# A change to a kernel

A Trainium2 kernel in Tile. Each change is traced through the code before it is run; then its result is given, and at the end why.

## The inputs

From the reference program:

~~~python
D_MODEL = 2048
BATCH = 1
SEQ = 256
DEPTH = 1
MIX_WIDTH = D_MODEL
ATTN_WIDTH = MIX_WIDTH // 2
CONV_WIDTH = MIX_WIDTH - ATTN_WIDTH
DIFF_HEAD_DIM = 64
DIFF_V_DIM = 2 * DIFF_HEAD_DIM
N_DIFF_HEADS = ATTN_WIDTH // DIFF_V_DIM
IN_COLS = 3 * ATTN_WIDTH + 2 * CONV_WIDTH
CONV_KERNEL = 31
D_FF = 5632
ROPE_THETA = 10000.0
Q_BLOCK = 128
RMS_EPS = 1e-6
LN_EPS = 1e-5
FFN_RESIDUAL_WEIGHT = 0.5
N_MOD = 9
POS_OFFSET_MAX = 1024
kernel_name = 'hybrid_diffattn_conformer_macaron_block'
_drawn_inputs = setup_inputs
def setup_inputs(seed: int = 0) -> dict:
    key = jax.random.key(seed)
    ks = jax.random.split(key, 32)
    f32 = jnp.float32
    D, F, L = D_MODEL, D_FF, DEPTH
    def nrm(k, shape, s):
        return jax.random.normal(k, shape, f32) * s
    gate_offset = jnp.repeat(jnp.tile(jnp.array([0.0, 0.0, 1.0], f32), 3), D)
    positions = (jnp.arange(SEQ, dtype=jnp.int32)[None, :]
                 + jax.random.randint(ks[2], (BATCH, 1), 0, POS_OFFSET_MAX, dtype=jnp.int32))
    return {
        'x': nrm(ks[0], (BATCH, SEQ, D), 1.0),
        'c': nrm(ks[1], (BATCH, D), 1.0),
        'positions': positions,
        'w_ada': nrm(ks[3], (L, D, N_MOD * D), 0.1 * D ** -0.5),
        'b_ada': nrm(ks[4], (L, N_MOD * D), 0.02) + gate_offset,
        'ffn1_norm': 1.0 + nrm(ks[5], (L, D), 0.02),
        'ffn1_w_gu': nrm(ks[6], (L, D, 2 * F), D ** -0.5),
        'ffn1_w_down': nrm(ks[7], (L, F, D), F ** -0.5),
        'mix_norm': 1.0 + nrm(ks[8], (L, D), 0.02),
        'w_in': nrm(ks[9], (L, D, IN_COLS), D ** -0.5),
        'q_norm': 1.0 + nrm(ks[10], (L, DIFF_HEAD_DIM), 0.02),
        'k_norm': 1.0 + nrm(ks[11], (L, DIFF_HEAD_DIM), 0.02),
        'lambda_q1': nrm(ks[12], (L, DIFF_HEAD_DIM), 0.1),
        'lambda_k1': nrm(ks[13], (L, DIFF_HEAD_DIM), 0.1),
        'lambda_q2': nrm(ks[14], (L, DIFF_HEAD_DIM), 0.1),
        'lambda_k2': nrm(ks[15], (L, DIFF_HEAD_DIM), 0.1),
        'subln': 1.0 + nrm(ks[16], (L, DIFF_V_DIM), 0.02),
        'conv_w': nrm(ks[17], (L, CONV_KERNEL, CONV_WIDTH), CONV_KERNEL ** -0.5),
        'conv_b': nrm(ks[18], (L, CONV_WIDTH), 0.02),
        'conv_ln_g': 1.0 + nrm(ks[19], (L, CONV_WIDTH), 0.02),
        'conv_ln_b': nrm(ks[20], (L, CONV_WIDTH), 0.02),
        'w_out': nrm(ks[21], (L, MIX_WIDTH, D), MIX_WIDTH ** -0.5),
        'ffn2_norm': 1.0 + nrm(ks[22], (L, D), 0.02),
        'ffn2_w_gu': nrm(ks[23], (L, D, 2 * F), D ** -0.5),
        'ffn2_w_down': nrm(ks[24], (L, F, D), F ** -0.5),
    }
def setup_inputs(seed=0):
    import zlib
    import numpy as np
    out = dict(_drawn_inputs(seed))
    spreads = {}
    factors = {'ffn1_norm': 5.569,
     'mix_norm': 3.45,
     'q_norm': 6.116,
     'k_norm': 6.576,
     'lambda_q2': 200.0,
     'subln': 155.055,
     'conv_b': 14.206,
     'conv_ln_g': 179.092,
     'conv_ln_b': 186.564,
     'ffn2_norm': 29.802,
     'lambda_q1': 3.284}
    for name, (base, spread) in spreads.items():
        noise = np.random.default_rng([zlib.crc32(name.encode()), seed]).standard_normal(out[name].shape)
        drawn = base * np.exp(spread * noise) if base else spread * noise
        out[name] = __import__('jax').numpy.asarray(drawn.astype(out[name].dtype))
    for name, factor in factors.items():
        out[name] = (out[name] * factor).astype(out[name].dtype)
    return out
~~~

## The kernel

This version passes the check below. Parts that the changes do not touch are left out, as marked.

~~~python
from collections import deque
from contextlib import ExitStack
import numpy as np
import concourse.bass as bass
import concourse.tile as tile
from concourse import mybir
from concourse._compat import with_exitstack
F32 = mybir.dt.float32
F32R = mybir.dt.float32r
BF16 = mybir.dt.bfloat16
I32 = mybir.dt.int32
AF = mybir.ActivationFunctionType
ALU = mybir.AluOpType
AX = mybir.AxisListType
P = 128
D = 2048
S = 256
NT = 2
KT = 16
F = 5632
NCH = 22
NFT = 44
# ... lines 23 to 28 stand in the diff
NEG = -1e30
_COLS = {}
def _cols():
    pos = 0
    for name, n in (("bada", 144), ("n1", 16), ("nm", 16), ("n2", 16), ("convw", 8 * CK), ("convb", 8),
                    ("lng", 8), ("lnb", 8), ("subln", 1), ("qn", DH), ("kn", DH), ("lam", 4 * DH),
                    ("inv", 32), ("ident", P), ("mask", P)):
        _COLS[name] = (pos, n)
        pos += n
    return pos
NCOLS = _cols()
@with_exitstack
def block_kernel(ctx: ExitStack, tc: tile.TileContext, x_in, c_in, pos_in, w_ada, small, w_gu1, w_dn1,
                 w_in, w_out, w_gu2, w_dn2, out):
    nc = tc.nc
    const = ctx.enter_context(tc.tile_pool(name="const", bufs=1))
    blkp = ctx.enter_context(tc.tile_pool(name="blkp", bufs=34))
    rawp = ctx.enter_context(tc.tile_pool(name="rawp", bufs=4))
    whp = ctx.enter_context(tc.tile_pool(name="whp", bufs=3))
    wlp = ctx.enter_context(tc.tile_pool(name="wlp", bufs=3))
    tmpp = ctx.enter_context(tc.tile_pool(name="tmpp", bufs=6))
    smp = ctx.enter_context(tc.tile_pool(name="smp", bufs=8))
    accp = ctx.enter_context(tc.tile_pool(name="accp", bufs=6, space=bass.MemoryType.PSUM))
    tpp = ctx.enter_context(tc.tile_pool(name="tpp", bufs=2, space=bass.MemoryType.PSUM))
    uid = [0]
    def nm(s):
        uid[0] += 1
        return f"{s}_{uid[0]}"
    def blk(shape, dtype=F32):
        return blkp.tile(shape, dtype, tag="blk", name=nm("blk"))
    def tmp(shape, dtype=F32):
        return tmpp.tile(shape, dtype, tag="tmp", name=nm("tmp"))
    def sm(shape, tag="sm"):
        return smp.tile(shape, F32, tag=tag, name=nm(tag))
    def acc_tile(shape=(P, 512)):
        return accp.tile(list(shape), F32, tag="acc", name=nm("acc"))
# ... lines 65 to 76 stand in the diff
    ident = col("ident")
    identb = const.tile([P, P], BF16, name="identb")
    nc.vector.tensor_copy(out=identb, in_=ident)
    maskb = const.tile([P, P], BF16, name="maskb")
    nc.vector.tensor_copy(out=maskb, in_=col("mask"))
    half = const.tile([P, 8], F32, name="half")
    nc.gpsimd.memset(half, -0.5)
    def rstd_of(ss, n, count, eps):
        nc.vector.tensor_scalar(out=ss, in0=ss, scalar1=1.0 / count, scalar2=eps, op0=ALU.mult, op1=ALU.add)
        nc.gpsimd.tensor_tensor(out=ss, in0=ss, in1=half[:, :n], op=ALU.pow)
    bg = deque()
    def fill(n):
        while n > 0 and bg:
            bg.popleft()()
            n -= 1
    def drain():
        while bg:
            bg.popleft()()
    ada_cols = {}
    def ada(j):
# ... lines 97 to 99 left out
        raw = rawp.tile([P, D], F32, tag="raw", name=nm("raw"))
        nc.sync.dma_start(out=raw, in_=w_ada[j])
        nc.vector.tensor_tensor_reduce(out=raw, in0=raw, in1=c_bc, scale=1.0, scalar=0.0, op0=ALU.mult,
                                       op1=ALU.add, accum_out=ada_cols[g][:, j % 8:j % 8 + 1])
        if j % 8 == 7:
            p0 = _COLS["bada"][0]
            nc.vector.tensor_add(out=ada_cols[g], in0=ada_cols[g], in1=cst[:, p0 + 8 * g:p0 + 8 * g + 8])
    ada_next = [0]
    credit = [0.0]
    def ada_until(j):
        while ada_next[0] < j:
            ada(ada_next[0])
            ada_next[0] += 1
    def ada_share(r, limit):
        credit[0] += r
        while credit[0] >= 1.0:
            credit[0] -= 1.0
            if ada_next[0] < limit:
                ada(ada_next[0])
                ada_next[0] += 1
    mods = {}
    def modulation(base, kb, norm):
        key = (base, kb)
        if key not in mods:
            a = ada_cols[(base + 8 * kb) // 8].rearrange("p (k two) -> p two k", two=2)
            G = const.tile([P, 4], F32, name=f"G{base}_{kb}")
            nc.vector.scalar_tensor_tensor(out=G, in0=a[:, 0, :], scalar=1.0, in1=col(norm)[:, 4 * kb:4 * kb + 4],
                                           op0=ALU.add, op1=ALU.mult)
            SH = const.tile([P, 4], F32, name=f"SH{base}_{kb}")
            nc.vector.tensor_copy(out=SH, in_=a[:, 1, :])
            mods[key] = (G, SH)
        return mods[key]
    def gate(base, scale):
        res = []
        for pr in range(2):
            b = blk([P, 2, 512])
            for i in range(2):
                n = 2 * pr + i
                tp = tp_tile((P, 4, P))
                for j in range(4):
                    g = base + 4 * n + j
                    nc.tensor.transpose(tp[:, j, :], ada_cols[g // 8][:, g % 8:g % 8 + 1].to_broadcast([P, P]), ident)
# ... lines 142 to 155 stand in the diff
    def mm3(acc, a, w, start, stop):
        ah, al = a
        wh, wl = w
# ... lines 159 to 226 stand in the diff
            tp = tp_tile((P, 2, S))
            for t in range(NT):
                nc.vector.tensor_add(out=p[:, t, :], in0=accs[t], in1=p[:, t, :])
                nc.scalar.activation(out=p[:, t, :256], in_=p[:, t, :256], func=AF.Silu)
                nc.vector.tensor_mul(out=p[:, t, 256:], in0=p[:, t, :256], in1=p[:, t, 256:])
                for i in range(2):
                    nc.tensor.transpose(tp[:, i, t * P:(t + 1) * P], p[:, t, 256 + i * P:256 + (i + 1) * P], ident)
            a = blk([P, 2, 2, S], F32R)
            split_from_psum(tp, a[:, 0], a[:, 1])
            aT[c] = a
        groups = [[0, 1, 2]] + [[c] for c in range(3, NCH)]
        pend = []
# ... lines 239 to 296 stand in the diff
    for t in range(NT):
        nc.vector.tensor_scalar(out=ang[:, t, :], in0=col("inv"), scalar1=pos_f[:, t:t + 1], scalar2=None,
                                op0=ALU.mult)
    trig = tmp([P, 2, NT, 32])
    two_pi = 2.0 * np.pi
    pieces, rest = [], two_pi
    for bits in (5, 13, 21):
        v = float(np.floor(rest * 2.0 ** bits) / 2.0 ** bits)
        pieces.append(v)
        rest -= v
    pieces.append(float(np.float32(rest)))
    magic = 1.5 * 2.0 ** 23
    for i, (quarter, shift) in enumerate(((0.25, np.pi / 2), (0.0, 0.0))):
        kq = tmp([P, NT, 32])
        nc.vector.tensor_scalar(out=kq, in0=ang, scalar1=1.0 / two_pi, scalar2=quarter, op0=ALU.mult, op1=ALU.add)
        nc.vector.tensor_scalar(out=kq, in0=kq, scalar1=magic, scalar2=None, op0=ALU.add)
        nc.vector.tensor_scalar(out=kq, in0=kq, scalar1=-magic, scalar2=None, op0=ALU.add)
        r = trig[:, i]
        src = ang
        for v in pieces:
            nc.vector.scalar_tensor_tensor(out=r, in0=kq, scalar=-v, in1=src, op0=ALU.mult, op1=ALU.add)
            src = r
        if shift:
            nc.vector.tensor_scalar(out=r, in0=r, scalar1=shift, scalar2=None, op0=ALU.add)
# ... lines 321 to 323 left out
    for name, sc in (("qn", 0.125), ("kn", 1.0)):
        g = col(name)
        gc = const.tile([P, NT, DH], F32, name=f"gc_{name}")
        gs = const.tile([P, NT, DH], F32, name=f"gs_{name}")
        for t in range(NT):
            for h2 in range(2):
                o = slice(32 * h2, 32 * h2 + 32)
                r = slice(32 - 32 * h2, 64 - 32 * h2)
                nc.vector.scalar_tensor_tensor(out=gc[:, t, o], in0=trig[:, 0, t, :], scalar=sc, in1=g[:, o],
                                               op0=ALU.mult, op1=ALU.mult)
                nc.vector.scalar_tensor_tensor(out=gs[:, t, o], in0=trig[:, 1, t, :], scalar=sc if h2 else -sc,
                                               in1=g[:, r], op0=ALU.mult, op1=ALU.mult)
        gcs[name] = (gc, gs)
    lam_p = col("lam")
    lsum = const.tile([P, 2], F32, name="lsum")
    for i in range(2):
        lt = tmp([P, DH])
        nc.vector.tensor_tensor_reduce(out=lt, in0=lam_p[:, 2 * i * DH:(2 * i + 1) * DH],
                                       in1=lam_p[:, (2 * i + 1) * DH:(2 * i + 2) * DH], scale=1.0, scalar=0.0,
                                       op0=ALU.mult, op1=ALU.add, accum_out=lsum[:, i:i + 1])
# ... lines 344 to 358 stand in the diff
        ct = 2 * cc + i
        y = ytile[ct // 4][:, ct % 4, :]
        p0 = _COLS["convw"][0] + ct * CK + j
        w = cst[:, p0:p0 + 1]
# ... lines 363 to 369 stand in the diff
        tp = tp_tile((P, 2, S))
        for t in range(NT):
            sg = tmp([P, 256])
            nc.scalar.activation(out=sg, in_=accs[t][:, 256:], func=AF.Sigmoid)
            u = tmp([P, 256])
            nc.vector.tensor_mul(out=u, in0=accs[t][:, :256], in1=sg)
            for i in range(2):
                nc.tensor.transpose(tp[:, i, t * P:(t + 1) * P], u[:, i * P:(i + 1) * P], ident)
        ub = blk([P, 2, S + CK - 1])
        nc.gpsimd.memset(ub[:, :, :CK - 1], 0.0)
        nc.scalar.copy(out=ub[:, :, CK - 1:], in_=tp)
        upad[cc] = ub
# ... lines 382 to 388 stand in the diff
            dst = blk([P, 4, S])
            qT[g] = dst
        else:
            dst = [blk([P, 4, S]) for _ in range(2)]
            nc.gpsimd.memset(dst[0][DH:, :, :], 0.0)
            nc.gpsimd.memset(dst[1][:DH, :, :], 0.0)
            kz[g] = dst
        for t in range(NT):
            a3 = accs[t].rearrange("p (h d) -> p h d", d=DH)
            sq = tmp([P, 8, DH])
            nc.scalar.activation(out=sq, in_=a3, func=AF.Square)
# ... lines 400 to 405 stand in the diff
            for h2 in range(2):
                o = slice(32 * h2, 32 * h2 + 32)
                r = slice(32 - 32 * h2, 64 - 32 * h2)
# ... lines 409 to 415 stand in the diff
                nc.tensor.transpose(tp[:, i, :], Af[:, i * P:(i + 1) * P], ident)
            ts = slice(t * P, (t + 1) * P)
            if name == "q":
                nc.scalar.copy(out=dst[:, :, ts], in_=tp)
            else:
                nc.scalar.copy(out=dst[0][:DH, :, ts], in_=tp[:DH])
                nc.scalar.copy(out=dst[1][DH:, :, ts], in_=tp[DH:])
    def v_chunk(g, accs):
        v = blk([P, NT, 512])
        for t in range(NT):
            nc.scalar.copy(out=v[:, t, :], in_=accs[t])
# ... lines 427 to 433 stand in the diff
            for kb in range(nk):
                o = sc[:, m, kb * P:(kb + 1) * P]
                nc.tensor.matmul(o, qT[g][:, hh_, qb * P:(qb + 1) * P], kz[g][m][:, hh_, kb * P:(kb + 1) * P],
                                 start=True, stop=kb != qb)
                if kb == qb:
# ... lines 439 to 460 stand in the diff
        for kb in range(nk):
            nc.tensor.matmul(av[:, hh_, :], aTs[:, kb, :], vv[g][:, kb, hh_ * P:(hh_ + 1) * P],
                             start=kb == 0, stop=kb == nk - 1)
        if hh_ == 3:
            sq = tmp([P, 4, P])
            nc.scalar.activation(out=sq, in_=av, func=AF.Square)
            rs = sm([P, 4], "rs4")
            nc.vector.tensor_reduce(out=rs, in_=sq, axis=AX.X, op=ALU.add)
            rstd_of(rs, 4, 2 * DH, RMS_EPS)
            on = tmp([P, 4, P])
            nc.vector.tensor_mul(out=on, in0=av, in1=rs.unsqueeze(2).to_broadcast([P, 4, P]))
            tp2 = tp_tile((P, 4, P))
            for i in range(4):
                nc.tensor.transpose(tp2[:, i, :], on[:, i, :], ident)
            if mh[g] is None:
                mh[g], ml[g] = blk([P, 4, S], F32R), blk([P, 4, S], F32R)
            ts = slice(qb * P, (qb + 1) * P)
            hi = mh[g][:, :, ts]
            nc.scalar.activation(out=hi, in_=tp2, func=AF.Identity, scale=sl)
            nc.vector.scalar_tensor_tensor(out=ml[g][:, :, ts], in0=tp2, scalar=sl, in1=hi.bitcast(F32),
                                           op0=ALU.mult, op1=ALU.subtract)
    def conv_ln():
# ... lines 483 to 490 stand in the diff
        for b in range(2):
            nc.vector.tensor_sub(out=ytile[b], in0=ytile[b], in1=mean.unsqueeze(1).to_broadcast([P, 4, S]))
# ... lines 493 to 504 stand in the diff
            for i in range(4):
                nc.scalar.activation(out=ytile[b][:, i, :], in_=ytile[b][:, i, :], func=AF.Silu,
                                     scale=cst[:, g0 + i:g0 + i + 1], bias=cst[:, b0 + i:b0 + i + 1])
# ... lines 508 to 586 stand in the diff
    g = {k: np.asarray(v) for k, v in inputs.items()}
    def cols(v, n):
        return v.reshape(n, P).T
    order = []
    for sh, sc, gt in ((0, 1, 2), (3, 4, 5), (6, 7, 8)):
        for k in range(KT):
            order += [(sc, k), (sh, k)]
        order += [(gt, k) for k in range(KT)]
    rows = [m * KT + k for m, k in order]
    w_ada = g["w_ada"][0].T.reshape(144, P, D)[rows]
    b_ada = g["b_ada"][0].reshape(144, P)[rows].T
    def rep(v):
        return np.broadcast_to(v.reshape(1, -1), (P, v.size))
    inv = (10000.0 ** (-np.arange(0, DH, 2, dtype=np.float64) / DH)).astype(np.float32)
    mask = np.where(np.arange(P)[None, :] <= np.arange(P)[:, None], 0.0, NEG).astype(np.float32)
    conv_w = g["conv_w"][0].T.reshape(8, P, CK).transpose(1, 0, 2).reshape(P, 8 * CK)
    parts = {
        "bada": b_ada, "n1": cols(g["ffn1_norm"][0], 16), "nm": cols(g["mix_norm"][0], 16),
        "n2": cols(g["ffn2_norm"][0], 16), "convw": conv_w, "convb": cols(g["conv_b"][0], 8),
        "lng": cols(g["conv_ln_g"][0], 8), "lnb": cols(g["conv_ln_b"][0], 8), "subln": cols(g["subln"][0], 1),
        "qn": rep(g["q_norm"][0]), "kn": rep(g["k_norm"][0]),
        "lam": rep(np.concatenate([g["lambda_q1"][0], g["lambda_k1"][0], g["lambda_q2"][0], g["lambda_k2"][0]])),
        "inv": rep(inv), "ident": np.eye(P, dtype=np.float32), "mask": mask,
    }
    small = np.concatenate([parts[n] for n in _COLS], axis=1)
    def tiles(w, cols_list):
        k = w.shape[0]
        w4 = w.reshape(k // 512, 4, P, -1)
        res = np.empty((len(cols_list), k // 512, P, 4, 512), w.dtype)
        for i, cl in enumerate(cols_list):
            o = 0
            for a, b in cl:
                res[i, :, :, :, o:o + b - a] = w4[..., a:b].transpose(0, 2, 1, 3)
                o += b - a
        return res.reshape(len(cols_list), k // 512, P, 2048)
    gu = [[(256 * c, 256 * c + 256), (F + 256 * c, F + 256 * c + 256)] for c in range(NCH)]
    dn = [[(512 * n, 512 * n + 512)] for n in range(4)]
    wi = [[(3072 + 256 * c, 3328 + 256 * c), (4096 + 256 * c, 4352 + 256 * c)] for c in range(4)]
# ... lines 625 to 631 stand in the diff
        "w_gu2": tiles(g["ffn2_w_gu"][0], gu), "w_dn2": tiles(g["ffn2_w_down"][0], dn),
    }
def kernel(**inputs):
    import concourse.bacc as bacc
    from concourse.bass_utils import run_bass_kernel_spmd
    nc = bacc.Bacc("TRN2", target_bir_lowering=False, num_devices=1, dynamic_dma_scratch_size=1024)
    arrays, args = {}, []
    for name, a in _layout(inputs).items():
        arrays[f"in_{name}_dram"] = a
        args.append(nc.dram_tensor(f"in_{name}_dram", a.shape, mybir.dt.from_np(a.dtype), kind="ExternalInput").ap())
    o = nc.dram_tensor("out_0_dram", (S, D), F32, kind="ExternalOutput").ap()
    with tile.TileContext(nc) as tc:
        block_kernel(tc, *args, o)
    r = run_bass_kernel_spmd(nc, [arrays], core_ids=[0])
    return r.results[0]["out_0_dram"].reshape(1, S, D)
~~~

## The check

Each version is built for the chip and then run in the instruction-level simulator with its race detector on. The run must end, and the outputs must be finite and agree with the reference within bounds. A version can fail by a data race, a semaphore race, a deadlock, NaN or inf, wrong values, a read of memory that it has not written, or a refusal by the build. The simulator fills memory that was never written with NaN and refuses most reads of bytes that still belong to an earlier tile. Tile gives a tile its slot at its first write; tiles of one tag take their slots in the order in which the code first writes them, while other ready work may be reordered; a deadlock over slots is found when the kernel is built.

## Change 1, to the kernel above

~~~diff
--- before.py
+++ after.py
@@ -23,6 +23,7 @@
 H = 8
 DH = 64
 CK = 31
+TAPS = 7
 RMS_EPS = 1e-6
 LN_EPS = 1e-5
 LAM_INIT = 0.8 - 0.6 * float(np.exp(-0.3 * 0))
@@ -65,12 +66,20 @@
     def tp_tile(shape=(P, 512)):
         return tpp.tile(list(shape), F32, tag="tp", name=nm("tp"))
     c_bc = const.tile([P, D], F32, name="c_bc")
-    nc.sync.dma_start(out=c_bc, in_=c_in.partition_broadcast(P))
+    c_row = [blk([1, 1024]) for _ in range(2)]
+    ones_r = tmp([1, P])
+    nc.gpsimd.memset(ones_r, 1.0)
+    for i in range(2):
+        nc.sync.dma_start(out=c_row[i], in_=c_in[:, i * 1024:(i + 1) * 1024])
+        for j in range(2):
+            pc = acc_tile()
+            nc.tensor.matmul(pc, ones_r, c_row[i][:, j * 512:(j + 1) * 512], start=True, stop=True)
+            o = (2 * i + j) * 512
+            nc.scalar.activation(out=c_bc[:, o:o + 512], in_=pc, func=AF.Silu)
     cst = const.tile([P, NCOLS], F32, name="cst")
     nc.scalar.dma_start(out=cst, in_=small)
     pos_i = const.tile([P, NT], I32, name="pos_i")
     nc.scalar.dma_start(out=pos_i, in_=pos_in)
-    nc.scalar.activation(out=c_bc, in_=c_bc, func=AF.Silu)
     def col(name):
         p0, n = _COLS[name]
         return cst[:, p0:p0 + n]
@@ -142,14 +151,14 @@
                 nc.scalar.mul(out=b[:, i, :], in_=tp.rearrange("p a b -> p (a b)"), mul=scale)
                 res.append(b[:, i, :])
         return res
-    def w_tile(src):
+    def w_tile(src, held=False):
         raw = rawp.tile([P, 4, 512], F32, tag="raw", name=nm("raw"))
         nc.sync.dma_start(out=raw, in_=src.rearrange("p (k n) -> p k n", k=4))
         parts = []
         for h in range(2):
-            hi = whp.tile([P, 2, 512], F32R, tag="whi", name=nm("whi"))
+            hi = blk([P, 2, 512], F32R) if held else whp.tile([P, 2, 512], F32R, tag="whi", name=nm("whi"))
             nc.scalar.copy(out=hi, in_=raw[:, 2 * h:2 * h + 2, :])
-            lo = wlp.tile([P, 2, 512], F32R, tag="wlo", name=nm("wlo"))
+            lo = blk([P, 2, 512], F32R) if held else wlp.tile([P, 2, 512], F32R, tag="wlo", name=nm("wlo"))
             nc.vector.tensor_sub(out=lo, in0=raw[:, 2 * h:2 * h + 2, :], in1=hi.bitcast(F32))
             parts.append((hi, lo))
         return lambda j: (parts[j // 2][0][:, j % 2, :], parts[j // 2][1][:, j % 2, :])
@@ -159,68 +168,90 @@
         nc.tensor.matmul(acc, ah, wh, start=start, stop=False)
         nc.tensor.matmul(acc, ah, wl, start=False, stop=False)
         nc.tensor.matmul(acc, al, wh, start=False, stop=stop)
-    def mm_tile(accs, w, act, k0, start, stop, tmajor=False):
-        order = [(t, j) for t in range(NT) for j in range(4)] if tmajor else \
-                [(t, j) for j in range(4) for t in range(NT)]
-        for t, j in order:
-            mm3(accs[t], act(k0 + j, t), w(j), start and j == 0, stop and j == 3)
+    def mm_tile(accs, w, act, k0, start, stop, ts=(0, 1)):
+        for j in range(4):
+            for t in ts:
+                mm3(accs[t], act(k0 + j, t), w(j), start and j == 0, stop and j == 3)
     def split_from_psum(tp, hi, lo):
         nc.scalar.copy(out=hi, in_=tp)
         nc.vector.tensor_sub(out=lo, in0=tp, in1=hi.bitcast(F32))
     x = []
-    ss = sm([P, NT, 4], "ss")
     def square_sum(n, t, dst):
         q = tmp([P, 512])
         nc.scalar.activation(out=q, in_=x[n][:, t, :], func=AF.Square, accum_out=dst[:, t, n:n + 1])
-    def norm_begin(ss_):
-        rs = []
-        for t in range(NT):
+    class Norm:
+        def __init__(self, base, norm, ss_):
+            self.base, self.norm, self.ss = base, norm, ss_
+            self.r = [None] * NT
+            self.hh, self.hl = [None] * 4, [None] * 4
+            self.done = set()
+        def rstd(self, t):
             r = sm([P, 1], "rstd")
-            nc.vector.tensor_reduce(out=r, in_=ss_[:, t, :], axis=AX.X, op=ALU.add)
+            nc.vector.tensor_reduce(out=r, in_=self.ss[:, t, :], axis=AX.X, op=ALU.add)
             rstd_of(r, 1, D, RMS_EPS)
-            rs.append(r)
-        hh = [blk([P, 4, S], F32R) for _ in range(4)]
-        hl = [blk([P, 4, S], F32R) for _ in range(4)]
-        return rs, hh, hl
-    def norm_piece(st, kb, base, norm, ts=(0, 1)):
-        rs, hh, hl = st
-        G, SH = modulation(base, kb, norm)
-        for t in ts:
+            self.r[t] = r
+        def piece(self, kb, t, fine=False):
+            if (kb, t) in self.done:
+                return
+            self.done.add((kb, t))
+            if self.r[t] is None:
+                self.rstd(t)
+            if self.hh[kb] is None:
+                self.hh[kb], self.hl[kb] = blk([P, 4, S], F32R), blk([P, 4, S], F32R)
+            G, SH = modulation(self.base, kb, self.norm)
             xn = tmp([P, 512])
-            nc.vector.tensor_scalar(out=xn, in0=x[kb][:, t, :], scalar1=rs[t], scalar2=None, op0=ALU.mult)
+            if fine:
+                nc.vector.tensor_scalar(out=xn, in0=x[kb][:, t, :], scalar1=self.r[t], scalar2=None, op0=ALU.mult)
+            else:
+                nc.scalar.activation(out=xn, in_=x[kb][:, t, :], func=AF.Copy, scale=self.r[t])
             tp = tp_tile((P, 4, P))
             for j in range(4):
                 nc.tensor.transpose(tp[:, j, :], xn[:, j * P:(j + 1) * P], ident)
             hf = tmp([P, 4, P])
+            hi = self.hh[kb][:, :, t * P:(t + 1) * P]
+            lo = self.hl[kb][:, :, t * P:(t + 1) * P]
             for j in range(4):
-                nc.vector.tensor_scalar(out=hf[:, j, :], in0=tp[:, j, :], scalar1=G[:, j:j + 1],
-                                        scalar2=SH[:, j:j + 1], op0=ALU.mult, op1=ALU.add)
-            hi = hh[kb][:, :, t * P:(t + 1) * P]
-            nc.scalar.copy(out=hi, in_=hf)
-            nc.vector.tensor_sub(out=hl[kb][:, :, t * P:(t + 1) * P], in0=hf, in1=hi.bitcast(F32))
-    def h_act(st):
-        _, hh, hl = st
-        return lambda k, t: (hh[k // 4][:, k % 4, t * P:(t + 1) * P], hl[k // 4][:, k % 4, t * P:(t + 1) * P])
-    def ffn(st, base, norm, w_gu, w_dn, gate_base, ada_a, ada_b, last):
-        nonlocal ss
-        act = h_act(st)
-        parts = []
-        for c in range(NCH):
+                if fine or j < 2:
+                    nc.vector.tensor_scalar(out=hf[:, j, :], in0=tp[:, j, :], scalar1=G[:, j:j + 1],
+                                            scalar2=SH[:, j:j + 1], op0=ALU.mult, op1=ALU.add)
+                else:
+                    nc.scalar.activation(out=hf[:, j, :], in_=tp[:, j, :], func=AF.Identity, scale=G[:, j:j + 1],
+                                         bias=SH[:, j:j + 1])
+                if fine:
+                    nc.scalar.copy(out=hi[:, j, :], in_=hf[:, j, :])
+                    nc.vector.tensor_sub(out=lo[:, j, :], in0=hf[:, j, :], in1=hi[:, j, :].bitcast(F32))
+            if not fine:
+                nc.scalar.copy(out=hi, in_=hf)
+                nc.vector.tensor_sub(out=lo, in0=hf, in1=hi.bitcast(F32))
+        def act(self, k, t):
+            sl_ = (slice(None), k % 4, slice(t * P, (t + 1) * P))
+            return self.hh[k // 4][sl_], self.hl[k // 4][sl_]
+    HOLD = 3
+    def ffn(st, w_gu, w_dn, gate_base, ada_a, ada_b, nxt):
+        base = st.base
+        act = st.act
+        parts = [None] * NCH
+        def stage_a(c, w, accs, ts):
+            mm_tile(accs, w, act, 0, True, True, ts)
+            if parts[c] is None:
+                parts[c] = blk([P, NT, 512])
+            for t in ts:
+                nc.scalar.copy(out=parts[c][:, t, :], in_=accs[t])
+        def pieces():
+            for kb in range(1, 4):
+                if ada_next[0] >= base + 8 * kb + 8:
+                    for t in range(NT):
+                        st.piece(kb, t)
+        first = [(c, w_tile(w_gu[c, 0], True), [acc_tile() for _ in range(NT)]) for c in range(HOLD)]
+        for t in range(NT):
+            for c, w, accs in first:
+                stage_a(c, w, accs, (t,))
+        ada_share(ada_a[0] * HOLD, ada_a[1])
+        for c in range(HOLD, NCH):
             w = w_tile(w_gu[c, 0])
-            accs = [acc_tile() for _ in range(NT)]
-            mm_tile(accs, w, act, 0, True, True)
-            p = blk([P, NT, 512])
-            nc.scalar.copy(out=p[:, 0, :], in_=accs[0])
-            nc.scalar.copy(out=p[:, 1, :], in_=accs[1])
-            parts.append(p)
+            stage_a(c, w, [acc_tile() for _ in range(NT)], (0, 1))
             ada_share(ada_a[0], ada_a[1])
-            for kb in range(1, 4):
-                if (base, kb) not in mods and ada_next[0] >= base + 8 * kb + 8:
-                    norm_piece(st, kb, base, norm)
-        ada_until(base + 32)
-        for kb in range(1, 4):
-            if (base, kb) not in mods:
-                norm_piece(st, kb, base, norm)
+            pieces()
         aT = [None] * NCH
         def finish(c, accs):
             p = parts[c]
@@ -239,58 +270,75 @@
         for g in groups:
             accs = {c: [acc_tile() for _ in range(NT)] for c in g}
             for pc in range(1, 4):
+                ada_until(base + 8 * pc + 8)
+                pieces()
                 for c in g:
                     w = w_tile(w_gu[c, pc])
                     mm_tile(accs[c], w, act, 4 * pc, pc == 1, pc == 3)
-                    ada_share(ada_b[0], ada_b[1])
+                    if len(g) > 1:
+                        ada_share(ada_a[0], ada_a[1])
+                        pieces()
+                    else:
+                        ada_share(ada_b[0], ada_b[1])
                     if pc == 1:
                         while pend:
                             finish(*pend.pop(0))
             for c in g:
                 pend.append((c, accs[c]))
-        last_pend = pend
         def a_act(k, t):
             a = aT[k // 2]
             return a[:, 0, k % 2, t * P:(t + 1) * P], a[:, 1, k % 2, t * P:(t + 1) * P]
-        nss = sm([P, NT, 4], "ss")
         gbc = None
-        def evac(n, accs):
-            for t in range(NT):
+        def evac(n, accs, ts=(0, 1)):
+            for t in ts:
                 m = tmp([P, 512])
                 nc.vector.tensor_mul(out=m, in0=accs[t], in1=gbc[n])
                 nc.vector.tensor_add(out=x[n][:, t, :], in0=x[n][:, t, :], in1=m)
-                if last:
+                if nxt is None:
                     nc.sync.dma_start(out=out[t * P:(t + 1) * P, n * 512:(n + 1) * 512], in_=x[n][:, t, :])
                 else:
-                    square_sum(n, t, nss)
+                    square_sum(n, t, nxt.ss)
         prev = None
         for n in range(4):
             accs = [acc_tile() for _ in range(NT)]
+            held = []
             for pc in range(11):
-                w = w_tile(w_dn[n, pc])
-                mm_tile(accs, w, a_act, 4 * pc, pc == 0, pc == 10, tmajor=(n == 3 and pc == 10))
+                hold = n == 3 and pc >= 11 - HOLD
+                w = w_tile(w_dn[n, pc], hold)
                 ada_share(ada_b[0], ada_b[1])
+                if hold:
+                    held.append((pc, w))
+                    continue
+                mm_tile(accs, w, a_act, 4 * pc, pc == 0, pc == 10)
                 if pc == 0:
-                    while last_pend:
-                        finish(*last_pend.pop(0))
+                    while pend:
+                        finish(*pend.pop(0))
                     if prev is not None:
                         evac(*prev)
                         prev = None
                 if n == 0 and pc == 2:
                     ada_until(gate_base + 16)
                     gbc = gate(gate_base, 0.5)
+            if held:
+                if nxt is not None:
+                    ada_until(nxt.base + 8)
+                for t in range(NT):
+                    for pc, w in held:
+                        mm_tile(accs, w, a_act, 4 * pc, pc == 0, pc == 10, (t,))
+                    evac(n, accs, (t,))
+                    if nxt is not None:
+                        nxt.piece(0, t, True)
             prev = (n, accs)
-        evac(*prev)
-        ss = nss
-    ada_until(2)
+    norm1 = Norm(0, "n1", sm([P, NT, 4], "ss"))
+    norm_m = Norm(48, "nm", sm([P, NT, 4], "ss"))
+    norm2 = Norm(96, "n2", sm([P, NT, 4], "ss"))
     for n in range(4):
         b = blk([P, NT, 512])
         nc.sync.dma_start(out=b, in_=x_in[:, n * 512:(n + 1) * 512].rearrange("(t p) n -> p t n", p=P))
         x.append(b)
+        for t in range(NT):
+            square_sum(n, t, norm1.ss)
     ada_until(8)
-    for n in range(4):
-        for t in range(NT):
-            square_sum(n, t, ss)
     pos_f = const.tile([P, NT], F32, name="pos_f")
     nc.vector.tensor_copy(out=pos_f, in_=pos_i)
     ang = const.tile([P, NT, 32], F32, name="ang")
@@ -344,15 +392,11 @@
     nlam = const.tile([P, 1], F32, name="nlam")
     sl = const.tile([P, 1], F32, name="sl")
     nc.vector.tensor_scalar(out=sl, in0=col("subln"), scalar1=1.0 - LAM_INIT, scalar2=None, op0=ALU.mult)
-    st = norm_begin(ss)
-    norm_piece(st, 0, 0, "n1")
-    ffn(st, 0, "n1", w_gu1, w_dn1, 32, (0.78, 32), (0.5, 96), False)
-    ada_until(96)
-    st = norm_begin(ss)
-    for kb in range(4):
-        norm_piece(st, kb, 48, "nm", (0,))
-        norm_piece(st, kb, 48, "nm", (1,))
-    act = h_act(st)
+    for t in range(NT):
+        norm1.piece(0, t, True)
+    ffn(norm1, w_gu1, w_dn1, 32, (0.78, 32), (0.72, 104), norm_m)
+    st = norm_m
+    act = st.act
     upad = [None] * 4
     ytile = [blk([P, 4, S]) for _ in range(2)]
     def conv_tap(cc, i, j):
@@ -363,7 +407,7 @@
         u = upad[cc][:, i, j:j + S]
         if j == 0:
             b0 = _COLS["convb"][0] + ct
-            nc.vector.tensor_scalar(out=y, in0=u, scalar1=w, scalar2=cst[:, b0:b0 + 1], op0=ALU.mult, op1=ALU.add)
+            nc.scalar.activation(out=y, in_=u, func=AF.Identity, scale=w, bias=cst[:, b0:b0 + 1])
         else:
             nc.vector.scalar_tensor_tensor(out=y, in0=u, scalar=w, in1=y, op0=ALU.mult, op1=ALU.add)
     def conv_chunk(cc, accs):
@@ -382,7 +426,7 @@
         for j in range(CK):
             for i in range(2):
                 bg.append(lambda i=i, j=j: conv_tap(cc, i, j))
-    qT, kz, vv = {}, {}, {}
+    qT, kz, vv, rq_of = {}, {}, {}, {}
     def qk_chunk(name, g, accs):
         gc, gs = gcs["qn" if name == "q" else "kn"]
         if name == "q":
@@ -400,6 +444,8 @@
             rs = sm([P, 8], "rs8")
             nc.vector.tensor_reduce(out=rs, in_=sq, axis=AX.X, op=ALU.add)
             rstd_of(rs, 8, DH, RMS_EPS)
+            if name == "q":
+                rq_of[g, t] = rs
             A = tmp([P, 8, DH])
             nc.vector.tensor_mul(out=A, in0=a3, in1=gc[:, t, :].unsqueeze(1).to_broadcast([P, 8, DH]))
             B = tmp([P, 8, DH])
@@ -409,7 +455,8 @@
                 nc.vector.tensor_mul(out=B[:, :, o], in0=a3[:, :, r],
                                      in1=gs[:, t, o].unsqueeze(1).to_broadcast([P, 8, 32]))
             nc.vector.tensor_add(out=A, in0=A, in1=B)
-            nc.vector.tensor_mul(out=A, in0=A, in1=rs.unsqueeze(2).to_broadcast([P, 8, DH]))
+            if name == "k":
+                nc.vector.tensor_mul(out=A, in0=A, in1=rs.unsqueeze(2).to_broadcast([P, 8, DH]))
             tp = tp_tile((P, 4, P))
             Af = A.rearrange("p h d -> p (h d)")
             for i in range(4):
@@ -427,7 +474,8 @@
         vv[g] = v
     mh, ml = [None] * 4, [None] * 4
     avs = {}
-    def attn_unit(g, qb, hh_):
+    aTs_of = {}
+    def attn_probs(g, qb, hh_):
         nk = qb + 1
         sc = acc_tile((P, 2, S))
         for m in range(2):
@@ -439,22 +487,27 @@
                     nc.tensor.matmul(o, identb, maskb, start=False, stop=True)
         nmax = sm([P, 2], "nmax")
         nc.vector.tensor_reduce(out=nmax, in_=sc[:, :, :nk * P], axis=AX.X, op=ALU.max, negate=True)
+        rq = rq_of[g, qb][:, 2 * hh_:2 * hh_ + 2]
+        nc.vector.tensor_mul(out=nmax, in0=nmax, in1=rq)
         pr = tmp([P, 2, S])
         sums = sm([P, 2], "sums")
         for m in range(2):
             nc.scalar.activation(out=pr[:, m, :nk * P], in_=sc[:, m, :nk * P], func=AF.Exp, bias=nmax[:, m:m + 1],
-                                 scale=1.0, accum_out=sums[:, m:m + 1])
+                                 scale=rq[:, m:m + 1], accum_out=sums[:, m:m + 1])
         nc.vector.reciprocal(out=sums, in_=sums)
         nc.vector.tensor_mul(out=sums[:, 1:2], in0=sums[:, 1:2], in1=nlam)
-        nc.vector.tensor_scalar(out=pr[:, 1, :nk * P], in0=pr[:, 1, :nk * P], scalar1=sums[:, 1:2], scalar2=None,
-                                op0=ALU.mult)
+        nc.scalar.activation(out=pr[:, 1, :nk * P], in_=pr[:, 1, :nk * P], func=AF.Copy, scale=sums[:, 1:2])
         nc.vector.scalar_tensor_tensor(out=pr[:, 0, :nk * P], in0=pr[:, 0, :nk * P], scalar=sums[:, 0:1],
                                        in1=pr[:, 1, :nk * P], op0=ALU.mult, op1=ALU.add)
         tp = tp_tile((P, 2, P))
         for kb in range(nk):
             nc.tensor.transpose(tp[:, kb, :], pr[:, 0, kb * P:(kb + 1) * P], ident)
-        aTs = tmp([P, 2, P])
-        nc.scalar.copy(out=aTs[:, :nk, :], in_=tp[:, :nk, :])
+        if hh_ == 0:
+            aTs_of[g, qb] = blk([P, 4, 2, P])
+        nc.scalar.copy(out=aTs_of[g, qb][:, hh_, :nk, :], in_=tp[:, :nk, :])
+    def attn_av(g, qb, hh_):
+        nk = qb + 1
+        aTs = aTs_of[g, qb][:, hh_]
         if hh_ == 0:
             avs[(g, qb)] = acc_tile((P, 4, P))
         av = avs[(g, qb)]
@@ -483,8 +536,6 @@
         mean = acc_tile((P, S))
         ones = tmp([P, P])
         nc.gpsimd.memset(ones, 1.0 / 1024.0)
-        hs = tmp([P, S])
-        nc.gpsimd.memset(hs, -0.5)
         for ct in range(8):
             nc.tensor.matmul(mean, ones, ytile[ct // 4][:, ct % 4, :], start=ct == 0, stop=ct == 7)
         sqs = []
@@ -493,12 +544,17 @@
             q = blk([P, 4, S])
             nc.scalar.activation(out=q, in_=ytile[b], func=AF.Square)
             sqs.append(q)
-        var = acc_tile((P, S))
-        for ct in range(8):
-            nc.tensor.matmul(var, ones, sqs[ct // 4][:, ct % 4, :], start=ct == 0, stop=ct == 7)
-        rs = tmp([P, S])
-        nc.vector.tensor_scalar(out=rs, in0=var, scalar1=LN_EPS, scalar2=None, op0=ALU.add)
-        nc.gpsimd.tensor_tensor(out=rs, in0=rs, in1=hs, op=ALU.pow)
+        var = acc_tile((P, NT))
+        for t in range(NT):
+            for ct in range(8):
+                nc.tensor.matmul(var[:, t:t + 1], sqs[ct // 4][:, ct % 4, t * P:(t + 1) * P], ones[:, :1],
+                                 start=ct == 0, stop=ct == 7)
+        rv = sm([P, NT], "rv")
+        nc.vector.tensor_scalar(out=rv, in0=var, scalar1=LN_EPS, scalar2=None, op0=ALU.add)
+        nc.gpsimd.tensor_tensor(out=rv, in0=rv, in1=half[:, :NT], op=ALU.pow)
+        rs = tp_tile((P, S))
+        for t in range(NT):
+            nc.tensor.transpose(rs[:, t * P:(t + 1) * P], rv[:, t:t + 1].to_broadcast([P, P]), ident)
         for b in range(2):
             nc.vector.tensor_mul(out=ytile[b], in0=ytile[b], in1=rs.unsqueeze(1).to_broadcast([P, 4, S]))
             g0, b0 = _COLS["lng"][0] + 4 * b, _COLS["lnb"][0] + 4 * b
@@ -508,79 +564,95 @@
             mh[2 + b], ml[2 + b] = blk([P, 4, S], F32R), blk([P, 4, S], F32R)
             nc.scalar.copy(out=mh[2 + b], in_=ytile[b])
             nc.vector.tensor_sub(out=ml[2 + b], in0=ytile[b], in1=mh[2 + b].bitcast(F32))
-    pend = []
+    kinds = [("q", 0), ("k", 0), ("q", 1), ("k", 1), ("v", 0), ("v", 1)]
+    probs, avq = deque(), deque()
     def finish_mix(ci, accs):
         if ci < 4:
             conv_chunk(ci, accs)
+            return
+        kind, g = kinds[ci - 4]
+        if kind == "v":
+            v_chunk(g, accs)
+            avq.extend((g, qb, h_) for qb in range(2) for h_ in range(4))
         else:
-            kind, g = "qkv"[(ci - 4) % 3], (ci - 4) // 3
-            if kind == "v":
-                v_chunk(g, accs)
+            qk_chunk(kind, g, accs)
+            if kind == "k":
+                probs.extend((g, qb, h_) for qb in range(2) for h_ in range(4))
+    pend = []
+    for ci in range(10):
+        accs = [acc_tile() for _ in range(NT)]
+        held = []
+        for pc in range(4):
+            hold = ci == 0 and pc < HOLD
+            for t in range(NT):
+                st.piece(pc, t) if not hold else None
+            w = w_tile(w_in[ci, pc], hold)
+            if hold:
+                held.append((pc, w))
+                if pc < HOLD - 1:
+                    continue
+                for t in range(NT):
+                    for p_, w_ in held:
+                        st.piece(p_, t)
+                        mm_tile(accs, w_, act, 4 * p_, p_ == 0, p_ == 3, (t,))
             else:
-                qk_chunk(kind, g, accs)
-    units = deque()
-    def lam_now():
-        nc.scalar.activation(out=lsum, in_=lsum, func=AF.Exp)
-        nc.vector.tensor_sub(out=nlam, in0=lsum[:, 1:2], in1=lsum[:, 0:1])
-        nc.vector.tensor_scalar(out=nlam, in0=nlam, scalar1=-LAM_INIT, scalar2=None, op0=ALU.add)
-    for g in [[0, 1], [2], [3]] + [[c] for c in range(4, 10)]:
-        accs = {c: [acc_tile() for _ in range(NT)] for c in g}
-        for pc in range(4):
-            for c in g:
-                w = w_tile(w_in[c, pc])
-                mm_tile(accs[c], w, act, 4 * pc, pc == 0, pc == 3)
-                if pc == 0:
-                    while pend:
-                        finish_mix(*pend.pop(0))
-                    if c == 7:
-                        lam_now()
-                        for qb in range(2):
-                            for hh_ in range(4):
-                                units.append((0, qb, hh_))
-                fill(6)
-                if units:
-                    attn_unit(*units.popleft())
-        for c in g:
-            pend.append((c, accs[c]))
-    while units:
-        attn_unit(*units.popleft())
+                mm_tile(accs, w, act, 4 * pc, pc == 0, pc == 3)
+            if pc == 0:
+                while pend:
+                    finish_mix(*pend.pop(0))
+            fill(TAPS)
+            if probs:
+                attn_probs(*probs.popleft())
+            if avq:
+                attn_av(*avq.popleft())
+        if ci == 7:
+            nc.scalar.activation(out=lsum, in_=lsum, func=AF.Exp)
+            nc.vector.tensor_sub(out=nlam, in0=lsum[:, 1:2], in1=lsum[:, 0:1])
+            nc.vector.tensor_scalar(out=nlam, in0=nlam, scalar1=-LAM_INIT, scalar2=None, op0=ALU.add)
+        pend.append((ci, accs))
+    gbc = gate(80, 1.0)
     while pend:
         finish_mix(*pend.pop(0))
-    drain()
-    conv_ln()
-    for qb in range(2):
-        for hh_ in range(4):
-            attn_unit(1, qb, hh_)
-    gbc = gate(80, 1.0)
+    while probs:
+        attn_probs(*probs.popleft())
+    while avq:
+        attn_av(*avq.popleft())
     def m_act(k, t):
         return mh[k // 4][:, k % 4, t * P:(t + 1) * P], ml[k // 4][:, k % 4, t * P:(t + 1) * P]
-    nss = sm([P, NT, 4], "ss")
-    def evac_out(n, accs):
-        for t in range(NT):
+    def evac_out(n, accs, ts=(0, 1)):
+        for t in ts:
             m = tmp([P, 512])
             nc.vector.tensor_mul(out=m, in0=accs[t], in1=gbc[n])
             nc.vector.tensor_add(out=x[n][:, t, :], in0=x[n][:, t, :], in1=m)
-            square_sum(n, t, nss)
-    prev = []
-    for g in ([0, 1], [2], [3]):
-        accs = {n: [acc_tile() for _ in range(NT)] for n in g}
-        order = (0, 2, 3, 1)
-        for i, pc in enumerate(order):
-            for n in g:
-                w = w_tile(w_out[n, pc])
-                mm_tile(accs[n], w, m_act, 4 * pc, i == 0, i == 3, tmajor=(n == 3 and i == 3))
-                if i == 0:
-                    while prev:
-                        evac_out(*prev.pop(0))
-        for n in g:
-            prev.append((n, accs[n]))
-    while prev:
-        evac_out(*prev.pop(0))
-    ss = nss
+            square_sum(n, t, norm2.ss)
     ada_until(104)
-    st = norm_begin(ss)
-    norm_piece(st, 0, 96, "n2")
-    ffn(st, 96, "n2", w_gu2, w_dn2, 128, (0.78, 128), (0.5, 144), True)
+    accs = {}
+    for pc in range(4):
+        if pc == 2:
+            drain()
+            conv_ln()
+        for n in range(3):
+            if pc == 0:
+                accs[n] = [acc_tile() for _ in range(NT)]
+            w = w_tile(w_out[n, pc])
+            mm_tile(accs[n], w, m_act, 4 * pc, pc == 0, pc == 3)
+            fill(TAPS)
+    last = [acc_tile() for _ in range(NT)]
+    held = []
+    for pc in range(4):
+        w = w_tile(w_out[3, pc], pc > 0)
+        if pc == 0:
+            mm_tile(last, w, m_act, 0, True, False)
+            for n in range(3):
+                evac_out(n, accs[n])
+        else:
+            held.append((pc, w))
+    for t in range(NT):
+        for pc, w in held:
+            mm_tile(last, w, m_act, 4 * pc, False, pc == 3, (t,))
+        evac_out(3, last, (t,))
+        norm2.piece(0, t, True)
+    ffn(norm2, w_gu2, w_dn2, 128, (0.78, 128), (0.5, 144), None)
 def _f(a):
     return np.ascontiguousarray(a)
 def _layout(inputs):
@@ -625,7 +697,7 @@
     for hg in range(2):
         wi += [[(1024 * m + 512 * hg, 1024 * m + 512 * hg + 512)] for m in range(3)]
     return {
-        "x": _f(g["x"][0]), "c": _f(g["c"][0]), "positions": _f(g["positions"][0].reshape(NT, P).T),
+        "x": _f(g["x"][0]), "c": _f(g["c"]), "positions": _f(g["positions"][0].reshape(NT, P).T),
         "w_ada": _f(w_ada), "small": _f(small),
         "w_gu1": tiles(g["ffn1_w_gu"][0], gu), "w_dn1": tiles(g["ffn1_w_down"][0], dn),
         "w_in": tiles(g["w_in"][0], wi), "w_out": tiles(g["w_out"][0], dn),
~~~

### Trace

1. Hunks in order.
- `TAPS = 7` added.
- `c_bc` is built from `c_row` (tag "blk"), `ones_r` (tag "tmp") and four "acc" banks by matmul.
- `w_tile` gains `held`, which puts hi and lo in "blk".
- `mm_tile` takes `ts`; class `Norm` replaces the norm helpers.
- `ffn` holds 3 weight tiles at its start and at its end, and evacuates the last column per `t`.
- Three "ss" tiles are made; the j == 0 convolution tap moves to ScalarE.
- The q scale moves into the Exp through `rq_of` (tag "rs8").
- `attn_unit` splits into `attn_probs` and `attn_av`, with `aTs_of` in "blk".
- `conv_ln` computes the variance per token in `var` [P, 2], then transposes into a "tp" tile.
- The mix loop is rewritten, with a new chunk order and a new place for the `nlam` code.
- `w_out` runs three columns together, with `conv_ln` before pc 2.
- `c` keeps shape (1, 2048).

2. `c_bc`. Is the matmul legal? `ones_r` [1,128] and `c_row[i][:, j*512:...]` [1,512] both start at partition 0, and the output is 512 fp32, one bank. Offsets o are 0, 512, 1024, 1536, so all 2048 columns are written, and Silu is applied on the way out. `c_in` is now (1, 2048), matching `"c": _f(g["c"])`. This closes.

3. "blk" slots in FFN1, 34 of 4 KiB. At the start: x 4, hh[0] and hl[0] 2, held 3 × 4 = 12, parts 3, which is 21. The held tiles end with `stage_a`. Later: x 4, h 6 (`hh[0]` and `hl[0]` are last read in `stage_a`, before the kb 3 pair is written), parts 22 = 32, which fits. In `finish`, `a` is first written after the transposes that read `parts[c]` last, so each `a` finds a slot free, at the latest that of its part.
At n == 3, pc 8: the aT of pc 0 to 7 (16 tiles) have had their last read, leaving x 4, aT 6, gate 2, held 12 and hh/hl of `nxt` 2 = 26. It fits.

4. `Norm` ordering. Does `rstd(t)` read a complete `ss`? Columns n = 0, 1, 2 are written when the next column's pc 0 runs `evac(*prev)`; column 3 by `evac(n, accs, (t,))`, directly before `nxt.piece(0, t, True)`. Row t is complete. For `norm1` the squares are in the x load loop. Modulation for base 48 needs `ada_next` at least 56, given by `ada_until(nxt.base + 8)`. The later pieces need 80: after 32, there are 57 + 44 = 101 shares of 0.72, about 72, so ada reaches about 104. This closes.

5. "acc" slots in the FFN: `first` writes 3 × 2 = 6 tiles. All are read by `nc.scalar.copy(out=parts[c][:, t, :], ...)` with no further need, so they are released before the groups. The group [0,1,2] takes 6, and `finish` of those writes "tp" and "blk" only, so it can proceed while chunk 3 waits for its banks. No cycle.

6. Mix loop, ci = 0. pc 0 and 1 only load; at pc 2 the loop runs t = 0 over p_ 0, 1, 2, then t = 1. Start is at p_ == 0 for each bank, stop at pc 3. Each `accs[t]` is its own bank, so the groups do not share a zero region. Closed.

7. `nlam`. Who writes it before `attn_probs` reads it in `nc.vector.tensor_mul(out=sums[:, 1:2], in0=sums[:, 1:2], in1=nlam)`? With `kinds`, ci 5 is ("k", 0). It goes to `pend` at the end of ci 5 and is finished at ci 6, pc 0, which extends `probs` with 8 units. `if probs: attn_probs(...)` then runs in the same trip: ci 6 takes units 0 to 3, ci 7 takes 4 to 7. The code under `if ci == 7:` stands after the pc loop of ci 7. So all eight units of g = 0 read `nlam` ahead of its only printed write. Before, `lam_now()` came before `units.append`. This is a real fault: bytes never written are read.

8. `rs8`: q0, k0, q1, k1 at two tiles each make 8 in 8 slots; no reuse overwrites `rq_of`. `nmax` is -max(raw) times a positive rq, and the Exp scale is rq, so the shift is consistent. The q values are scaled only by gc and gs, as meant. Closed.

9. `w_out` and the six "acc" slots. `accp` has `bufs=6`. For pc == 0, `accs[n] = [acc_tile() for _ in range(NT)]` with n = 0, 1, 2 writes 6 tiles. Their last accesses are in `evac_out(n, accs[n])`, after pc 3. At pc == 2 `conv_ln()` runs, and there `mean = acc_tile((P, S))` is first written by the ones matmul, as the seventh tile of the tag.
Can one of the six be released first? Release needs `evac_out`, which needs the pc 2 and pc 3 matmuls. These read `m_act(8..15)`, which is `mh[2]`, `mh[3]`, `ml[2]` and `ml[3]`. Those are written at the end of `conv_ln`, from `ytile` after `tensor_sub(... mean ...)`, so they need `mean`. The chain is: `mean` needs a slot, the slot needs `evac_out`, `evac_out` needs the pc 2 matmul, and that needs `mean`. Smaller shape does not help: the tag is the same and the slots are counted by tag. Reordering ready work cannot break it, as each link is a data dependency or a slot. `var` would want an eighth tile.
The earlier form ran `conv_ln()` before any `w_out` bank was taken. PSUM has no spare: the Trainium skill's PSUM page gives 8 banks per partition, and 6 + 2 "tp" use them.

10. Remaining places. `conv_ln`: `var[:, t:t+1]` has start at ct 0 for t = 0, then again for t = 1. By the PSUM page the second start clears bits, not data, and the t = 0 group is finished. The `rs` transpose of a broadcast column fits one bank. Held `w_out` tiles 12 + x 4 + gate 2 + mh/ml 8 + n2 2 = 28 slots fit.

11. Weighing. Two faults are met on every schedule. The read of `nlam` without a write is a matter of running the program in the simulator, unless the builder itself stops at it. The slot cycle over "acc" at `mean` is found while the kernel is built, before any instruction runs, so it should be met first. The forecast is a deadlock over the six accumulator slots, with the unwritten `nlam` as the second possibility.

Verdict before the run: it deadlocks (chance of passing: 2 in 100).

### Result

The version deadlocked.

~~~text
DeadlockException: Deadlock detected!
Tile acc_1488_8391 (needed by I-8394, InstMatmult from kernel.py::540) is waiting for a slot of tag 'acc' of pool 'accp' (bufs=6); all of that tag's slots are held by acc_1452_8181, acc_1453_8182, acc_1459_8217, acc_1460_8218, acc_1466_8253, acc_1467_8254.
Tile whi_1507_8489 (needed by I-8490, InstTensorCopy from kernel.py::160) is waiting for a slot of tag 'whi' of pool 'whp' (bufs=3); all of that tag's slots are held by whi_1500_8451, whi_1502_8455, whi_1505_8485.
Tile raw_1524_8619 (needed by I-8620, InstDMACopy from kernel.py::156) is waiting for a slot of tag 'raw' of pool 'rawp' (bufs=4); all of that tag's slots are held by raw_1504_8483, raw_1509_8517, raw_1514_8551, raw_1519_8585.
If the tiles on a line above must be live at the same time, raise bufs= for their tag or give some of them another tag.
  line 715, in kernel: with tile.TileContext(nc) as tc:
~~~

## Trying a fix

Step 9's cycle: `mean` (acc_1488_8391) waits while `accs` holds all six `acc` slots; two `tp` slots are free. Step 7's `nlam` code must follow ci 5. Missed by the trace: `kinds` is q, k, q, k, v, v, while `_layout` still packs `w_in` as q, k, v twice.

~~~diff
--- before.py
+++ after.py
@@ -534,5 +534,5 @@
                                            op0=ALU.mult, op1=ALU.subtract)
     def conv_ln():
-        mean = acc_tile((P, S))
+        mean = tp_tile((P, S))
         ones = tmp([P, P])
         nc.gpsimd.memset(ones, 1.0 / 1024.0)
@@ -545,5 +545,5 @@
             nc.scalar.activation(out=q, in_=ytile[b], func=AF.Square)
             sqs.append(q)
-        var = acc_tile((P, NT))
+        var = tp_tile((P, NT))
         for t in range(NT):
             for ct in range(8):
@@ -606,5 +606,5 @@
             if avq:
                 attn_av(*avq.popleft())
-        if ci == 7:
+        if ci == 5:
             nc.scalar.activation(out=lsum, in_=lsum, func=AF.Exp)
             nc.vector.tensor_sub(out=nlam, in0=lsum[:, 1:2], in1=lsum[:, 0:1])
@@ -695,6 +695,6 @@
     dn = [[(512 * n, 512 * n + 512)] for n in range(4)]
     wi = [[(3072 + 256 * c, 3328 + 256 * c), (4096 + 256 * c, 4352 + 256 * c)] for c in range(4)]
-    for hg in range(2):
-        wi += [[(1024 * m + 512 * hg, 1024 * m + 512 * hg + 512)] for m in range(3)]
+    wi += [[(1024 * m + 512 * hg, 1024 * m + 512 * hg + 512)]
+           for m, hg in ((0, 0), (1, 0), (0, 1), (1, 1), (2, 0), (2, 1))]
     return {
         "x": _f(g["x"][0]), "c": _f(g["c"]), "positions": _f(g["positions"][0].reshape(NT, P).T),
~~~

`conv_ln` now writes `mean`, `var` and `rs` in the two `tp` slots; `mean` is last read by the subtractions ahead of `var`, so `rs` finds its slot free. `nlam` is written before ci 6 reads it, and each `w_in` chunk matches its kind. The `last` banks wait only for `evac_out`, which needs no such bank. The remaining risk is a hidden slot wait elsewhere or a value error in the rewritten mix; passing is likely. Chance of passing: 82 in 100.

The patched version passed the check.

The patched version was not run on a chip. The pass shows that no slot cycle is left at build time and that the outputs agree. The hunks for `nlam` and `w_in` were not tested alone, so neither is proven. "`nlam` code must follow ci 5" is too strict: it need only precede the first `attn_probs`, at ci 6. The patch cures the fault and keeps the three open columns; `mean` and `var` now share two slots with the transposes.

## Why change 1 failed

The rule comes from the code and the message: `accp` has `bufs=6`, and a tag's slot is free only after its tile's last access, so a helper called while all six are open must not want a seventh unless one of them can close without its output. The kernel before the change ran `conv_ln()` before any `w_out` bank was taken. Both `tp_tile` lines are needed, since `var` would have met the same full tag.

On a chip. The build stops while the instructions are being ordered, so no program exists and nothing reaches a chip.

The trace in hindsight. The forecast was right, by the true cause. Step 9 decided it. The result settles the doubt in step 11: the builder meets the slot cycle first.

The read of step 7 was never reached, since the build stopped, and the patched version removes it. The trace missed a third fault, also not run: with `kinds` as changed and `wi` as it was, chunks 6 to 8 would get the wrong weights. The patched version reorders `wi` to match.

To carry over. When a loop is regrouped so that several accumulators stay open across a helper call, count the helper's tiles of the same tag against `bufs` and ask whether the open accumulators can close without the helper's output. When a chunk order changes, compare it with the host layout that packs the weights.
